# A change to a kernel

A Trainium2 kernel in raw Bass. Each change is traced through the code before it is run; then its result is given, and at the end why.

## The inputs

From the reference program:

~~~python
D_MODEL = 1024
BATCH = 1
SEQ = 256
DEPTH = 1
DEC_BATCH = 1
DEC_SEQ = 64
PAST_LEN = 256
CHUNK = 64
Q_BLOCK = 128
A_HEADS = 8
A_DH = 64
A_DV = 2 * A_DH
B_HEADS = 16
B_DH = 64
ROPE_THETA = 500000.0
ROPE_DIMS = A_DH // 4
N_GROUPS = 4
EXP_PER_GROUP = 8
N_EXPERTS = N_GROUPS * EXP_PER_GROUP
TOP_K = 2
D_EXPERT = 256
EPS = 1e-6
NEG_INF = -1e30
A_QW = 2 * A_HEADS * A_DH
A_KW = 2 * A_HEADS * A_DH
A_VW = A_HEADS * A_DV
B_W = B_HEADS * B_DH
IN_COLS = A_QW + A_KW + A_VW + 3 * B_W + 2 * D_MODEL
kernel_name = 'hybrid_diffattn_stickbreak_hmoe_stream_step'
_drawn_inputs = setup_inputs
def setup_inputs(seed: int = 0) -> dict:
    key = jax.random.key(seed)
    ks = jax.random.split(key, 32)
    f32 = jnp.float32
    def nrm(k, shape, scale):
        return jax.random.normal(k, shape, dtype=f32) * scale
    D = D_MODEL
    return {
        'x_prompt': nrm(ks[0], (BATCH, SEQ, D), 1.0),
        'x_sample': nrm(ks[1], (DEC_BATCH, DEC_SEQ, D), 1.0),
        'cache_a_k': nrm(ks[2], (DEPTH, DEC_BATCH, PAST_LEN, 2 * A_HEADS, A_DH), 1.0),
        'cache_a_v': nrm(ks[3], (DEPTH, DEC_BATCH, PAST_LEN, A_HEADS, A_DV), 1.0),
        'cache_b_k': nrm(ks[4], (DEPTH, DEC_BATCH, PAST_LEN, B_HEADS, B_DH), 1.0),
        'cache_b_v': nrm(ks[5], (DEPTH, DEC_BATCH, PAST_LEN, B_HEADS, B_DH), 1.0),
        'c_prompt': nrm(ks[6], (BATCH, D), 1.0),
        'c_sample': nrm(ks[7], (DEC_BATCH, D), 1.0),
        'norm1_g': 1.0 + nrm(ks[8], (DEPTH, D), 0.02),
        'norm2_g': 1.0 + nrm(ks[9], (DEPTH, D), 0.02),
        'w_ada': nrm(ks[10], (DEPTH, D, 6 * D), 0.5 * D ** -0.5),
        'b_ada': nrm(ks[11], (DEPTH, 6 * D), 0.02),
        'w_in': nrm(ks[12], (DEPTH, D, IN_COLS), D ** -0.5),
        'a_qnorm_g': 1.0 + nrm(ks[13], (DEPTH, A_DH), 0.02),
        'a_knorm_g': 1.0 + nrm(ks[14], (DEPTH, A_DH), 0.02),
        'a_lam_q1': nrm(ks[15], (DEPTH, A_DH), 0.1),
        'a_lam_k1': nrm(ks[16], (DEPTH, A_DH), 0.1),
        'a_lam_q2': nrm(ks[17], (DEPTH, A_DH), 0.1),
        'a_lam_k2': nrm(ks[18], (DEPTH, A_DH), 0.1),
        'a_subln_g': 1.0 + nrm(ks[19], (DEPTH, A_DV), 0.02),
        'w_oa': nrm(ks[20], (DEPTH, A_VW, D), A_VW ** -0.5),
        'w_ob': nrm(ks[21], (DEPTH, B_W, D), B_W ** -0.5),
        'w_out': nrm(ks[22], (DEPTH, D, D), D ** -0.5),
        'w_rg': nrm(ks[23], (DEPTH, D, N_GROUPS), D ** -0.5),
        'b_rg': nrm(ks[24], (DEPTH, N_GROUPS), 0.01),
        'w_re': nrm(ks[25], (DEPTH, D, N_EXPERTS), D ** -0.5),
        'b_re': nrm(ks[26], (DEPTH, N_EXPERTS), 0.01),
        'w1': nrm(ks[27], (DEPTH, N_EXPERTS, D, D_EXPERT), D ** -0.5),
        'w3': nrm(ks[28], (DEPTH, N_EXPERTS, D, D_EXPERT), D ** -0.5),
        'w2': nrm(ks[29], (DEPTH, N_EXPERTS, D_EXPERT, D), D_EXPERT ** -0.5),
    }
def setup_inputs(seed=0):
    import zlib
    import numpy as np
    out = dict(_drawn_inputs(seed))
    spreads = {}
    factors = {'cache_b_k': 7.11,
     'cache_b_v': 3.284,
     'norm1_g': 3.039,
     'norm2_g': 6.121,
     'a_qnorm_g': 8.0,
     'a_knorm_g': 2.926,
     'a_lam_q1': 7.977,
     'a_lam_k1': 8.0,
     'a_lam_q2': 8.0,
     'a_lam_k2': 8.0,
     'a_subln_g': 8.0,
     'b_rg': 8.0,
     'b_re': 8.0,
     'cache_a_k': 8.0,
     'cache_a_v': 8.0}
    for name, (base, spread) in spreads.items():
        noise = np.random.default_rng([zlib.crc32(name.encode()), seed]).standard_normal(out[name].shape)
        drawn = base * np.exp(spread * noise) if base else spread * noise
        out[name] = __import__('jax').numpy.asarray(drawn.astype(out[name].dtype))
    for name, factor in factors.items():
        out[name] = (out[name] * factor).astype(out[name].dtype)
    return out
~~~

## The kernel

This version passes the check below. Parts that the changes do not touch are left out, as marked.

~~~python
from contextlib import ExitStack
import numpy as np
import concourse.bass as bass
from concourse import mybir
P = 128
D = 1024
KD = D // P
SEQ, DEC, PAST = 256, 64, 256
TOK = SEQ + DEC
TILES = 3
PADDED = TILES * P
A_HEADS, B_PAIRS = 8, 8
GROUPS, PER_GROUP = 4, 8
EXPERTS = GROUPS * PER_GROUP
PAIRS = EXPERTS // 2
RING = 3
FE = 256
SLOTS = 64
MAX_ROUNDS = TOK // SLOTS
SENT = PAIRS - 2
HALF = D // 2
EPS = 1e-6
ADA_GROUP = (0, 0, 0, 1, 1, 1, 2, 3)
NEG = -1e30
NO_ROW = 1 << 16
LAM_INIT = 0.2
ADA_COLS = 256
UNIT = 3 * P
LATE = 0
MIX_COLS = 256
ALU = mybir.AluOpType
ACT = mybir.ActivationFunctionType
AX = mybir.AxisListType.X
# ... lines 34 to 37 left out
C_ID, C_TRI, C_LT, C_ROPEC, C_ROPES = 0, 128, 256, 384, 432
C_THR, C_W4, C_W8, C_ALL = 480, 485, 489, 497
L_SLOT, L_FOLD, L_ROW, L_COL, L_ALL = 0, 128, 164, 176, 304
# ... lines 41 to 46 left out
    half = 8
# ... lines 48 to 65 left out
SEQUENCES = ((0, slice(0, SEQ)), (1, slice(SEQ, TOK)))
PADDED_SEQUENCES = ((0, slice(0, SEQ)), (1, slice(SEQ, PADDED)))
def rows_of(t):
    return P if t < 2 else DEC
def build(nc, t_in, t_out):
    g = t_in
    ctx = ExitStack()
    with ctx:
        def sem(name):
            return ctx.enter_context(nc.semaphore(name))
        top = nc.sbuf_base
        end = top + nc.sbuf_bytes_remaining
        def place(name, shape, dt, at):
            assert at + 4 * int(np.prod(shape[1:])) <= end, name
            return nc.alloc_sbuf_tensor_at(name, shape, dt, offset=at)
        cursor = [(top + 31) // 32 * 32]
        def take(name, shape, dt=F32):
            at = cursor[0]
            cursor[0] += (4 * int(np.prod(shape[1:])) + 31) // 32 * 32
            return place(name, shape, dt, at)
# ... lines 86 to 88 left out
        before = cst[:, C_LT:C_LT + P]
# ... lines 90 to 183 left out
        g1b, gain2b, shift2b = (place(n, [P, 2, D], F32, b_end + 8 * D * j) for j, n in enumerate(("g1b", "gain2b", "shift2b")))
        ew = []
        cursor[0] = ew_at = raw_at - 2 * 4 * KD * FE
        for q in range(2 * RING):
            ew.append((take(f"e{q}_w1", [P, KD, FE]), take(f"e{q}_w3", [P, KD, FE]), take(f"e{q}_w2", [P, 2, D])))
        gaps = (ew[1][0], ew[2][0], ew[3][0])
        ring_pair = 2 * 4 * (2 * KD * FE + 2 * D)
        back_at = ew_at + (SENT - 1) % RING * ring_pair
        ya, yb, x_out = (place(n, [P, 5, HALF], F32, back_at + 20 * HALF * j) for j, n in enumerate(("ya", "yb", "x_out")))
# ... lines 193 to 207 left out
        cursor[0] = hT_at - 4 * KD * PADDED
        xgT = [take(f"xgT{j}", [P, KD, P]) for j in range(2)]
        sel = [place(f"sel{n}", [P, TOK], F32, cursor[0] - 8 * D + 4 * TOK * n) for n in range(2)]
        R = place("R", [P, 2 * TILES, P], F32, cursor[0] - 4 * D)
        hid = [take(f"hid{j}", [P, FE]) for j in range(2)]
        hidT = [take(f"hidT{j}", [P, 2, P]) for j in range(2)]
        assert cursor[0] <= hT_at
        cursor[0] = lam_at
        h_e = [take(f"h_e{j}", [P, FE]) for j in range(2)]
        late_cst = take("late_cst", [P, L_ALL])
        R_next = take("R_next", [P, TILES, P])
# ... lines 219 to 221 left out
        EV = place("EV", [P, 2 * TILES, 3, EXPERTS], F32, rw_at)
# ... lines 223 to 244 left out
        M = take("M", [P, TILES, EXPERTS])
# ... lines 246 to 250 left out
        ps = ctx.enter_context(nc.psum_tensor("ps", [P, 8, 512], F32))
        h2_dram = nc.dram_tensor("h2_rows", [PADDED, D], F32).ap()
        mod_dram = nc.dram_tensor("mod_rows", [2, 4 * D], F32).ap()
        y_dram = nc.dram_tensor("expert_rows", [1 + 2 * TOK, D], F32).ap()
# ... lines 255 to 297 left out
        e_Ta = sem("e_Ta"); e_Tb = sem("e_Tb"); e_xTa = sem("e_xTa"); e_xTv = sem("e_xTv")
        e_up = sem("e_up"); e_h = sem("e_h"); e_exp = sem("e_exp"); e_hid = sem("e_hid")
        e_hT = sem("e_hT"); e_hTc = sem("e_hTc")
        e_y = sem("e_y"); e_ya = sem("e_ya"); e_yv = sem("e_yv")
# ... lines 302 to 304 left out
        ADA_BANK = 1
        S_A, S_MIXA, S_B, S_MIXB, S_OUT = 0, 8, 16, 24, 32
        UNITS = S_OUT + 4
# ... lines 308 to 310 left out
        def f32(ap):
            return ap.bitcast(F32)
        def weights(j, width):
            if width == LATE:
                return w_hi_n[j][:], w_lo_n[j][:], raw_n[j][:]
            return w_hi[j][:, :, 0:width], w_lo[j][:, :, 0:width], raw[j][:, :, 0:width]
        def ring_count(r, p):
            return r * len(range(p % RING, PAIRS, RING)) + p // RING + 1
        block = ctx.enter_context(nc.Block())
        @block.sync
        def _(sp):
            sp.dma_start(vec_rows[64:72, :], g["c_prompt"].rearrange("a (k p) -> (a k) p", p=P)).then_inc(small_in, 16)
            sp.dma_start(vec_rows[72:80, :], g["c_sample"].rearrange("a (k p) -> (a k) p", p=P)).then_inc(small_in, 16)
            def load_unit(base, h, j):
                for n in range(3):
                    sp.dma_start(raw[j][:, :, n * P:(n + 1) * P],
                                 w_in3[:, :, bass.ds(base + n * D + h * P, P)]).then_inc(raw_loaded[j], 16)
            def load_first(k):
                sp.dma_start(ada_first[k][:], w_ada3[:, k, 0:2 * D]).then_inc(ada_in[ADA_GROUP[k]], 16)
            def load_late(h, n):
                if not (isinstance(h, int) and h == 0):
                    sp.wait_ge(late_used, 2 * h + n - 1)
                sp.dma_start(ada_late[n][:], w_ada3[:, :, bass.ds((8 + 2 * h + n) * ADA_COLS, ADA_COLS)]).then_inc(late_in[n], 16)
# ... lines 334 to 341 left out
            def load_prj(j, src, c, late=False):
                sp.dma_start(weights(j, LATE if late else MIX_COLS)[2], src[:, :, bass.ds(c * MIX_COLS, MIX_COLS)]).then_inc(raw_loaded[j], 48)
            def cache(kc, vc, ks, vs, h, s):
                sp.dma_start(kc[:], ks.rearrange("(t p) n -> p t n", p=P)[:, :, bass.ds(h * P, P)]).then_inc(s, 16)
                sp.dma_start(vc[:], vs.rearrange("(t p) n -> p t n", p=P)[:, :, bass.ds(h * P, P)]).then_inc(s, 16)
            def store(src_k, src_v, outs, h, s):
                kp, vp, kss, vss = outs
                for dst, src in ((kp, src_k), (vp, src_v)):
                    sp.dma_start(dst.rearrange("(t p) n -> p t n", p=P)[:, :, bass.ds(h * P, P)], src[:, 0:2, :]).then_inc(s, 16)
                for dst, src in ((kss, src_k), (vss, src_v)):
                    sp.dma_start(dst[:, bass.ds(h * P, P)], src[0:DEC, 2, :]).then_inc(s, 16)
            def a_cache_load(h, j, first):
                if not first:
                    sp.wait_ge(a_qkT, h - 1)
                    sp.wait_ge(a_pv, h - 1)
                cache(a_kc[j], a_vc[j], g["cache_a_k"], g["cache_a_v"], h, a_cache[j])
            def a_weights(h, j):
                sp.wait_ge(split_done, S_A + h + 1)
                sp.wait_ge(a_proj, 3 * h + 1)
                load_unit(0, h + 2, j)
            def a_store(h, j):
                sp.wait_ge(a_roped, h + 1)
                store(stage[j][:, :, P:2 * P], stage[j][:, :, 2 * P:3 * P],
                      [t_out[n] for n in ("a_k_prompt", "a_v_prompt", "a_k_sample", "a_v_sample")], h, a_stored[j])
# ... lines 366 to 396 left out
            def mix_loads(gate_col, prj, s0, c):
                for j in range(2):
                    units = sp.to_reg(s0 + 2 * c - 1 + j)
                    sp.wait_ge(small_in, 16)
                    sp.wait_ge(split_done, units)
                    load_prj(j, prj if j else w_in3[:, :, gate_col:gate_col + D], c, s0 == S_MIXB)
# ... lines 403 to 420 left out
            def b_store(p, j):
                sp.wait_ge(b_tk_out, p + 1)
                sp.wait_ge(b_v_out, p + 1)
                store(b_ktok[j][:], b_v[j][:],
                      [t_out[n] for n in ("b_k_prompt", "b_v_prompt", "b_k_sample", "b_v_sample")], p, b_stored[j])
            def load_gap(n):
                sp.dma_start(gaps[n][:], g["w1"].rearrange("e (p k) f -> e p k f", k=KD)[n + 1]).then_inc(w1_in[(n + 1) // 2], 16)
# ... lines 428 to 457 left out
            def load_up(r, p):
# ... lines 459 to 465 left out
                q, after = p % RING, sp.to_reg(PAIRS * r + max(p, 2))
                for w, name, landed, used in ((0, "w1", w1_in, e_up), (1, "w3", w3_in, e_h)):
                    sp.wait_ge(small_in, 16)
                    sp.wait_ge(used, after)
                    if w == 0 and p == 1:
                        continue
                    for ks in (slice(0, KD // 2), slice(KD // 2, KD)) if w and p == PAIRS - 1 else (slice(0, KD),):
                        for half in range(2):
                            sp.dma_start(ew[2 * q + half][w][:, ks, :],
                                         g[name].rearrange("e (p k) f -> e p k f", k=KD)[2 * p + half][:, ks, :]).then_inc(w3_late if w and ks.start else landed[q], 16)
                sp.free_register(after)
            def load_down(r, p):
                q, after = p % RING, sp.to_reg(PAIRS * r + max(p, 2))
                sp.wait_ge(small_in, 16)
                sp.wait_ge(e_y, after)
                for half in range(2):
                    sp.dma_start(ew[2 * q + half][2][:],
                                 g["w2"].rearrange("e (p m) d -> e p m d", m=2)[2 * p + half]).then_inc(w2_in[q], 16)
                sp.free_register(after)
# ... lines 485 to 490 left out
                def whole(t):
                    for n, dst in enumerate((ya, yb)):
                        first = 1 + n * TOK + t * P
                        sp.dma_start(dst[:, 2 * t:2 * t + 2, :].rearrange("p b n -> p (b n)"), y_dram[first:first + P]).then_inc(back[t], 16)
# ... lines 495 to 502 left out
            def load_first_pair(r):
                def piece(half, w):
                    name, landed = (("w1", w1_in), ("w3", w3_in), ("w2", w2_in))[w]
                    src = (g[name].rearrange("e (p m) d -> e p m d", m=2) if w == 2 else
                           g[name].rearrange("e (p k) f -> e p k f", k=KD))[half]
                    sp.dma_start(ew[half][w][:], src).then_inc(landed[0], 16)
                after = sp.to_reg(PAIRS * r + 2)
                sp.wait_ge(x_o, 8)
                sp.wait_ge(e_h, after)
                sp.wait_ge(e_y, after)
                again = sp.to_reg(r * 1)
# ... lines 514 to 563 left out
        def _(pe):
            def bank(b):
                return ps[:, b, :]
            def mm3(out, lhs_hi, lhs_lo, rhs_hi, rhs_lo, first, last):
                nc.tensor.matmul(out, lhs_hi, rhs_hi, start=first, stop=False, skip_group_check=True)
                nc.tensor.matmul(out, lhs_hi, rhs_lo, start=False, stop=False, skip_group_check=True)
                return nc.tensor.matmul(out, lhs_lo, rhs_hi, start=False, stop=last, skip_group_check=True)
            def mm(out, lhs, rhs, first, last=True):
                return nc.tensor.matmul(out, lhs, rhs, start=first, stop=last, skip_group_check=True)
            for s in (e_up, e_up, e_h, e_h, e_y, e_y, e_hT, e_hT):
                pe.nop().then_inc(s, 1)
            pe.wait_ge(c_scaled, 2)
            nc.tensor.transpose(ps[:, 0, 0:80], vec_rows[:], ident[0:80, 0:80]).then_inc(col_T, 1)
            pe.wait_ge(vec_ready, 1)
            def rows_to_columns(src, k, b):
                for t in range(TILES):
                    last = nc.tensor.transpose(ps[:, b, t * P:(t + 1) * P], src[:, t, k * P:(k + 1) * P], ident)
                return last
            def first_columns(ks):
                for k in ks:
                    pe.wait_ge(ada_in[ADA_GROUP[k]], 16 * ADA_GROUP.count(ADA_GROUP[k]))
                    for j in range(4):
                        last = mm(ps[32 * j:32 * j + 32, 7, :], c_cols[:, k, :], ada_first[k][:, j * 512:(j + 1) * 512],
                                  k == 0, k == KD - 1)
                    last.then_inc(ada_used, 1)
# ... lines 589 to 600 left out
            def ada_round(h):
                for n in range(2):
                    pe.wait_ge(late_in[n], 16 * (h - 2))
                for k in range(KD):
                    for b in range(4):
                        last = mm(ps[32 * b:32 * b + 32, ADA_BANK, 384:512], c_cols[:, k, :],
                                  ada_late[b // 2][:, k, b % 2 * P:(b % 2 + 1) * P], k == 0, k == KD - 1)
                        if k == KD - 1 and b % 2:
                            last.then_inc(late_used, 1)
            def mix_products(j, m, ks, late=False):
                rhs_hi, rhs_lo = ((hT_hi, hT_lo), (oT_hi, oT_lo))[j]
                sl = slice(m * P, (m + 1) * P)
                hi, lo, _ = weights(j, LATE if late else MIX_COLS)
                for k in ks:
                    last = mm3(ps[:, 2 * j + m, 0:TOK], hi[:, k, sl], lo[:, k, sl],
                               rhs_hi[:, k, 0:TOK], rhs_lo[:, k, 0:TOK], k == 0, k == KD - 1)
                return last
            def mix_part(c, s0, j, first, begun=0):
                done, used = ((x_g, x_e), (x_o, x_mix))[j]
                pe.wait_ge(split_done, s0 + 2 * c + j + 1)
                if not first:
                    pe.wait_ge(used, (0 if s0 == S_MIXA else 8) + 2 * c)
                mix_products(j, 0, range(begun, KD), s0 == S_MIXB)
                mix_products(j, 1, range(KD), s0 == S_MIXB).then_inc(done, 1)
            def gate(c, s0, first):
                mix_part(c, s0, 0, first)
            def mix(c, s0, first, begun=0):
                if not first:
                    gate(c, s0, False)
                mix_part(c, s0, 1, first, begun)
# ... lines 631 to 699 left out
                def out_T(l):
                    pe.wait_ge(a_on, l + 1)
                    for t in range(TILES):
                        last = nc.tensor.transpose(ps[:, 4, t * P:(t + 1) * P], o_n[:, t, :], ident)
                    last.then_inc(a_oT, 1)
# ... lines 705 to 886 left out
            def out_part(u, t, ks):
                b, sl = t + 3 * (u % 2), slice(t * P, min((t + 1) * P, TOK))
                for k in ks:
                    last = mm3(ps[0:rows_of(t), b, 0:MIX_COLS], mT_hi[:, k, sl], mT_lo[:, k, sl],
                               w_hi_n[u % 2][:, k, :], w_lo_n[u % 2][:, k, :], k == 0, k == KD - 1)
                return last
# ... lines 893 to 914 left out
            pe.wait_ge(router_in, 64)
            for part, sl in enumerate((slice(0, SEQ), slice(SEQ, PADDED))):
                if part:
                    pe.wait_ge(h2_Tv, 2)
                else:
                    pe.wait_ge(h2_Ta, 4)
                for k in range(0, KD, 2):
                    for half in range(2):
                        c = slice(64 * half, 64 * half + 64)
                        last = mm(ps[c, 4 + 2 * part, sl], rw[:, k + half, :], xnT[:, k + half, sl], k == 0, k == KD - 2)
                last.then_inc(r_half, 1)
            pe.wait_ge(late_moves, 144)
# ... lines 927 to 931 left out
            def keep_clock(n):
                for _ in range(n):
                    mm(ps[:, 2, 0:PADDED], ident, xnT[:, 0, :], True)
# ... lines 935 to 943 left out
            def slot_table(r, rows_at):
                for n in range(2):
                    built = pe.to_reg(2 * r + n + 1)
                    pe.wait_ge(r_rows, 1)
                    pe.wait_ge(r_slot, built)
                    for t in range(TILES):
                        rows = rows_of(t)
                        last = mm(ps[:, 7, 0:3 * EXPERTS], rows_at[n][0:rows, t, :],
                                  EV[0:rows, 3 * n + t, :, :].rearrange("p a e -> p (a e)"), n == 0 and t == 0)
                    pe.free_register(built)
                    last.then_inc(tab_out, 1)
            slot_table(0, (R[:, 0:3, :], R[:, 3:6, :]))
            keep_clock(4)
            pe.wait_ge(rounds_ready, 1)
            rounds = pe.value_load(rnd_i[0:1, 0:1], min_val=1, max_val=MAX_ROUNDS)
            def gather_T(r, p):
                rows, n1 = pe.to_reg(16 * ring_count(r, p)), pe.to_reg(PAIRS * r + p + 1)
                pe.wait_ge(rounds_ready, 1)
                pe.wait_ge(gathered[p % RING], rows)
                pe.wait_ge(e_xTa, n1)
                for k in range(4):
                    last = nc.tensor.transpose(ps[:, 0, k * P:(k + 1) * P], xg[p % RING][:, k:D:KD], ident)
                last.then_inc(e_Ta, 1)
                pe.wait_ge(e_xTv, n1)
                for k in range(4, KD):
                    last = nc.tensor.transpose(ps[:, 1, (k - 4) * P:(k - 3) * P], xg[p % RING][:, k:D:KD], ident)
                last.then_inc(e_Tb, 1)
                pe.free_register(rows)
                pe.free_register(n1)
            def hidden(r, p):
                j, q = p % 2, p % RING
                loaded, n1, n2 = (pe.to_reg(v) for v in (32 * ring_count(r, p), PAIRS * r + p + 1, PAIRS * r + p + 2))
                pe.wait_ge(rounds_ready, 1)
                pe.wait_ge(w1_in[q], loaded)
                pe.wait_ge(e_xTa, n2)
                pe.wait_ge(e_xTv, n2)
                pe.wait_ge(e_hid, n1)
                last_pair = p == PAIRS - 1
                for w in range(2):
                    for k in range(KD):
                        if w and (k == 0 or last_pair and k == KD // 2):
                            gate = pe.to_reg(32 * (r + 1) if k else 32 * ring_count(r, p))
                            pe.wait_ge(rounds_ready, 1)
                            pe.wait_ge(w3_late if k else w3_in[q], gate)
                            pe.free_register(gate)
                        for half in range(2):
                            c = slice(SLOTS * half, SLOTS * (half + 1))
                            last = mm(ps[c, 2 + j, w * FE:(w + 1) * FE], xgT[j][:, k, c], ew[2 * q + half][w][:, k, :],
                                      w == 0 and k == 0, k == KD - 1)
                    last.then_inc((e_up, e_h)[w], 1)
                for v in (loaded, n1, n2):
                    pe.free_register(v)
            def hid_T(r, p):
                j = p % 2
                n1, n3 = pe.to_reg(PAIRS * r + p + 1), pe.to_reg(PAIRS * r + p + 3)
                pe.wait_ge(rounds_ready, 1)
                pe.wait_ge(e_hid, n3)
                pe.wait_ge(e_hTc, n1)
                for m in range(2):
                    last = nc.tensor.transpose(ps[:, 4, m * P:(m + 1) * P], hid[j][:, m:FE:2], ident)
                last.then_inc(e_hT, 1)
                pe.free_register(n1)
                pe.free_register(n3)
            def down(r, p):
                j, q = p % 2, p % RING
                loaded, n1, n2, n3 = (pe.to_reg(v) for v in (32 * ring_count(r, p), PAIRS * r + p + 1, PAIRS * r + p + 2,
                                                             SENT * r + min(p, SENT) + 1))
                pe.wait_ge(rounds_ready, 1)
                pe.wait_ge(w2_in[q], loaded)
                pe.wait_ge(e_hTc, n2)
                pe.wait_ge(e_ya, n3)
                pe.wait_ge(e_yv, n1)
                b = 3 if p == PAIRS - 1 else 5
                for part in range(2):
                    for m in range(2):
                        for half in range(2):
                            c = slice(SLOTS * half, SLOTS * (half + 1))
                            last = mm(ps[c, b + part, :], hidT[j][:, m, c], ew[2 * q + half][2][:, m, part * 512:(part + 1) * 512],
                                      m == 0, m == 1)
                last.then_inc(e_y, 1)
                for v in (loaded, n1, n2, n3):
                    pe.free_register(v)
            def rows_made(r, count):
                made = pe.to_reg(5 * r + count)
                pe.wait_ge(rounds_ready, 1)
                pe.wait_ge(oh_in, made)
                pe.free_register(made)
            def x_rows(t):
                for half in range(2):
                    if t < 2:
                        mm(ps[:, (0, 5)[t] + half, :], ident, x_sb[:, t, half * HALF:(half + 1) * HALF], True, False)
                if t == 2:
                    mm(ps[:, 2, :], ident, x_sb[:, 2, 0:HALF], True, False)
            def pair_rows(r, n, t):
                if n == 0:
                    rows_made(r, 2)
# ... lines 1040 to 1081 left out
        def _(act):
            A = nc.scalar.activation
# ... lines 1084 to 1092 left out
            def root(dst, tmp, src, n, done):
                A(tmp, src, ACT.Ln, bias=eps[:, 0:1], scale=1.0 / n)
                act.drain()
                A(dst, tmp, ACT.Exp, scale=-0.5).then_inc(done, 1)
            def norm_rows(scratch):
                for t in range(TILES):
                    A(scratch[:, t, :], x_sb[:, t, :], ACT.Square, accum_out=stat[:, t:t + 1])
                act.drain()
                root(rstd[:], stat_ln[:], stat[:], D, n_rstd)
            def norm_out():
                for k in range(0, KD, 2):
                    act.wait_ge(n_T, k + 1)
                    A(xnT[:, k, :], ps[:, k, 0:PADDED], ACT.Copy).then_inc(n_out_a, 1)
# ... lines 1106 to 1114 left out
            def split(j, loaded, used, width=UNIT):
                if loaded is None:
                    act.wait_ge(unit0_in, 48)
                else:
                    act.wait_ge(raw_loaded[j], loaded - 48 * (1 - j))
                if used is not None:
                    act.wait_ge(*used)
                hi, _, whole = weights(j, width)
                A(hi, whole, ACT.Copy).then_inc(split_hi, 1)
            def split_first(j, loaded, used, width):
                act.wait_ge(raw_loaded[j], loaded - 48 * (1 - j))
                if used is not None:
                    act.wait_ge(*used)
                A(w_hi[j][:, 0:KD // 2, 0:width], raw[j][:, 0:KD // 2, 0:width], ACT.Copy).then_inc(split_half, 1)
            def split_second(j, width):
                A(w_hi[j][:, KD // 2:KD, 0:width], raw[j][:, KD // 2:KD, 0:width], ACT.Copy).then_inc(split_hi, 1)
# ... lines 1131 to 1191 left out
                def out_hi(l):
                    act.wait_ge(a_oT, l + 1)
                    A(oT_hi[:, bass.ds(l, 1), :].rearrange("p a n -> p (a n)"), ps[:, 4, 0:TOK], ACT.Copy,
                      scale=subln[:, 0:1]).then_inc(a_ohi, 1)
# ... lines 1196 to 1236 left out
            def mix(c, s0, n0, next_loaded, first, last=False):
# ... lines 1238 to 1246 left out
                if next_loaded is not None:
                    if n0 or not first:
                        split(0, next_loaded, (x_g, n0 + c + 1), LATE if n0 else MIX_COLS)
                    if not last:
# ... lines 1251 to 1299 left out
            b_iteration(0, 0, True, False, False, 48 * 9)
            act.wait_ge(modT_step, 1)
            A(modT[:], ps[0:32, 4, 0:2 * P], ACT.Copy).then_inc(modT_step, 1)
            b_iteration(1, 1, True, True, False, 48 * 10)
            with act.Fori(1, 3) as i:
                for j in range(2):
                    b_iteration(2 * i + j, j, True, True, True, 48 * (i + 9 + j))
            b_iteration(6, 0, True, True, True, 48 * 12)
            b_iteration(7, 1, True, True, True, 48 * 13)
            b_iteration(8, 0, False, True, True, 48 * 13)
            b_iteration(9, 1, False, False, True, None)
            act.wait_ge(b_stored[1], 4 * 64)
            mix(0, S_MIXB, 4, 48 * 14, True)
            with act.Fori(1, 3) as c:
                mix(c, S_MIXB, 4, 48 * (c + 14), False)
            mix(3, S_MIXB, 4, 48 * 17, False, True)
            split(0, 48 * 18, (o_done, 3), LATE)
            split(1, 48 * 18, (o_done, 6), LATE)
            for t in range(TILES):
                col = slice(t, t + 1)
                act.wait_ge(o_added, 10 + t)
                A(sqs[:, t, :], x_sb[:, t, :], ACT.Square, accum_out=stat[:, col])
                act.drain()
                root(rstd[:, col], stat_ln[:, col], stat[:, col], D, n_rstd)
            for t in range(2):
                for half, b in enumerate(((0, 1), (2, 6))[t]):
                    act.wait_ge(h2_T, 2 * t + half + 1)
                    A(xnT[:, 4 * half:4 * half + 4, t * P:(t + 1) * P], ps[:, b, :].rearrange("p (k c) -> p k c", k=4),
                      ACT.Copy).then_inc(h2_Ta, 1)
            act.wait_ge(router_in, 64)
            for part, sl in enumerate((slice(0, SEQ), slice(SEQ, PADDED))):
                act.wait_ge(r_half, part + 1)
                A(lgT[:, sl], ps[:, 4 + 2 * part, sl], ACT.Identity, bias=rb[:, 0:1]).then_inc(r_lgT, 1)
            act.wait_ge(r_arg, 1)
            A(lsub[:], lsub[:], ACT.Exp).then_inc(r_exp, 1)
            act.wait_ge(r_arg, 2)
            A(e2[:], e2[:], ACT.Exp).then_inc(r_exp, 1)
            A(x_sb[DEC:P, 2, 0:HALF], x_sb[0:DEC, 2, HALF:D], ACT.Copy)
            act.wait_ge(rounds_ready, 1)
            for s in (e_xTa, e_hTc, e_ya):
                act.nop().then_inc(s, 1)
            rounds = act.value_load(rnd_i[0:1, 0:1], min_val=1, max_val=MAX_ROUNDS)
            def columns_out(r, p):
                act.wait_ge(e_Ta, PAIRS * r + p + 1)
                act.wait_ge(e_h, PAIRS * r + p + 1)
                A(xgT[p % 2][:, 0:4, :], ps[:, 0, :].rearrange("p (k s) -> p k s", k=4), ACT.Copy).then_inc(e_xTa, 1)
            def expo(r, p):
                act.wait_ge(e_h, PAIRS * r + p + 3)
                act.wait_ge(e_hid, PAIRS * r + p + 1)
                A(h_e[p % 2][:], ps[:, 2 + p % 2, 0:FE], ACT.Exp, scale=-1.0).then_inc(e_exp, 1)
            def hid_out(r, p):
                act.wait_ge(e_hT, PAIRS * r + p + 3)
                act.wait_ge(e_y, PAIRS * r + p + 1)
                A(hidT[p % 2][:], ps[:, 4, 0:2 * P].rearrange("p (m s) -> p m s", m=2), ACT.Copy).then_inc(e_hTc, 1)
            def rows_out(r, p):
                act.wait_ge(e_y, PAIRS * r + p + 3)
                act.wait_ge(y_stored[p % 2], 16 * (SENT // 2 * r + p // 2 + 1))
                A(y_sb[p % 2][:, 0:512], ps[:, 5, :], ACT.Copy, scale=row_w[:, p:p + 1]).then_inc(e_ya, 1)
            with act.Fori(0, rounds) as r:
                act.wait_ge(tab_ready, r + 1)
                columns_out(r, 0)
                for p in range(PAIRS):
                    expo(r, p)
                    if p + 1 < PAIRS:
                        columns_out(r, p + 1)
                    if p and p < SENT:
                        rows_out(r, p - 1)
                    hid_out(r, p)
                    if p == SENT - 1:
                        rows_out(r, p)
        @block.vector
        def _(dve):
            V = nc.vector
            for _ in range(2):
                dve.nop().then_inc(y_done, 1)
            dve.wait_ge(c_scaled, 1)
            V.tensor_scalar(c_sig[64:80, :], c_sig[64:80, :], 1.0, None, ALU.add)
            dve.drain()
            V.reciprocal(c_sig[64:80, :], c_sig[64:80, :])
            dve.drain()
            V.tensor_tensor(vec_rows[64:80, :], vec_rows[64:80, :], c_sig[64:80, :], ALU.mult).then_inc(c_scaled, 1)
            dve.wait_ge(col_T, 1)
            V.tensor_copy(vec_cols[:], ps[:, 0, 0:80])
            V.memset(c_cols[:], 0.0)
            dve.drain()
            V.tensor_copy(c_cols[:, :, 0:2], vec_cols[:, 64:80].rearrange("p (s k) -> p k s", s=2)).then_inc(vec_ready, 1)
            dve.drain()
            def scale_rows(dst, n0):
                dve.wait_ge(n_rstd, n0)
                for t in range(TILES):
                    V.tensor_scalar(dst[:, t, :], x_sb[:, t, :], rstd[:, t:t + 1], None, ALU.mult).then_inc(n_scaled, 1)
            def norm_out():
                for k in range(1, KD, 2):
                    dve.wait_ge(n_T, k + 1)
                    V.tensor_copy(xnT[:, k, :], ps[:, 0 if k == KD - 1 else k, 0:PADDED]).then_inc(n_out_v, 1)
            def modulate(dst, src, k, gain, shift, sequences=SEQUENCES):
                for s, sl in sequences:
                    last = V.tensor_scalar(dst[:, k, sl], src[:, sl], gain[:, k, s:s + 1],
                                           mod[:, shift + k, s:s + 1], ALU.mult, ALU.add)
                return last
# ... lines 1400 to 1415 left out
            def split(s, j, width=UNIT):
                dve.wait_ge(split_hi, s + 1)
                hi, lo, whole = weights(j, width)
                V.tensor_tensor(lo, whole, f32(hi),
                                ALU.subtract).then_inc(split_done, 1)
            def split_part(s, j, nth, width, n):
                ks = slice(n * KD // 2, (n + 1) * KD // 2)
                if n == 0:
                    dve.wait_ge(split_half, nth)
                else:
                    dve.wait_ge(split_hi, s + 1)
                last = V.tensor_tensor(w_lo[j][:, ks, 0:width], raw[j][:, ks, 0:width], f32(w_hi[j][:, ks, 0:width]),
                                       ALU.subtract)
                if n:
                    last.then_inc(split_done, 1)
            def split_halves(s, j, nth, width):
                for n in range(2):
                    split_part(s, j, nth, width, n)
# ... lines 1434 to 1439 left out
            def first_full(t, half):
                for k in range(4 * half, 4 * half + 4):
                    last = V.tensor_scalar(h_full[:, k, t * P:(t + 1) * P], xnT[:, k, t * P:(t + 1) * P], gain1[:, k, 0:1],
                                           mod[:, k, 0:1], ALU.mult, ALU.add)
                last.then_inc(h_mod, 1)
            def first_low(t, half):
                ks, sl = slice(4 * half, 4 * half + 4), slice(t * P, (t + 1) * P)
                dve.wait_ge(h_hi, 2 * t + half + 1)
                V.tensor_tensor(hT_lo[:, ks, sl], h_full[:, ks, sl], f32(hT_hi[:, ks, sl]), ALU.subtract).then_inc(h_ready, 1)
# ... lines 1449 to 1473 left out
            def combine(parts, f):
                V.reciprocal(a_rec[:, :, parts[0][0]:parts[-1][0] + 1], a_sum[:, :, parts[0][0]:parts[-1][0] + 1])
                dve.drain()
                V.tensor_scalar(a_rec[:, 1, parts[0][0]:parts[-1][0] + 1], a_rec[:, 1, parts[0][0]:parts[-1][0] + 1],
                                neg_lam[:, 0:1], None, ALU.mult)
                for t, sl in parts:
                    V.tensor_scalar(amap[:, sl], probs[0][:, sl], a_rec[:, 0, t:t + 1], None, ALU.mult)
                dve.drain()
                for t, sl in parts:
                    last = V.scalar_tensor_tensor(amap[:, sl], probs[1][:, sl], a_rec[:, 1, t:t + 1], amap[:, sl],
                                                  ALU.mult, ALU.add)
                last.then_inc(a_comb, 1)
# ... lines 1486 to 1488 left out
                def sample_max():
                    dve.wait_ge(a_s[1], h - 1)
                    V.tensor_reduce(a_mx[:, :, 2:3], ps[:, 5:7, 0:320], AX, ALU.max)
                    dve.drain()
                    V.tensor_scalar(a_nmx[:, :, 2:3], a_mx[:, :, 2:3], -1.0, None, ALU.mult).then_inc(a_max[1], 1)
                def sample_map():
                    dve.wait_ge(a_exp[1], h - 1)
                    combine([(2, slice(384, 704))], 1)
                def prompt_map(n):
                    dve.wait_ge(a_exp[0], n)
                    combine([(0, slice(0, 128)), (1, slice(128, 384))], 0)
# ... lines 1500 to 1632 left out
            def second_rows(t):
                dve.wait_ge(late_moves, 144)
                dve.wait_ge(n_rstd, t + 2)
                V.scalar_tensor_tensor(h2tok[:, t, :], x_sb[:, t, :], rstd[:, t:t + 1], gain2b[:, t // 2, :], ALU.mult, ALU.mult)
                dve.drain()
                V.tensor_tensor(h2tok[:, t, :], h2tok[:, t, :], shift2b[:, t // 2, :], ALU.add).then_inc(h2_ready, 1)
# ... lines 1639 to 1655 left out
            def bc(a, n):
                return a.unsqueeze(len(a.shape)).broadcast_to(list(a.shape) + [n])
            def row(a, n):
                return cst[:, a:a + n].unsqueeze(1).broadcast_to([P, TILES, n])
            def tt(out, a, b, op):
                ins = V.tensor_tensor(out, a, b, op)
                dve.drain()
                return ins
            def red(out, a, op):
                ins = V.tensor_reduce(out, a, AX, op)
                dve.drain()
                return ins
# ... lines 1668 to 1699 left out
            V.reciprocal(pg[:], pgsum[:])
            dve.wait_ge(r_exp, 2)
            V.tensor_scalar(wsum[:], e2[:], 1.0, None, ALU.add)
            dve.drain()
            V.reciprocal(wsum[:], wsum[:])
            dve.drain()
            tt(w_tok[:, 0], pg[:], wsum[:], ALU.mult)
            tt(w_tok[:, 1], w_tok[:, 0], e2[:], ALU.mult)
            V.tensor_tensor(EV[:, :, 2, :], E1[:].rearrange("p n t e -> p (n t) e"),
                            bc(w_tok[:].rearrange("p n t -> p (n t)"), EXPERTS), ALU.mult)
            dve.wait_ge(r_log, 2)
            tt(rtmp[:], E1[:], ps[:, 0, 0:96].rearrange("p (t e) -> p t e", t=TILES).unsqueeze(1).broadcast_to([P, 2, TILES, EXPERTS]),
               ALU.mult)
            red(rk[:].rearrange("p (n t) -> p n t", n=2), rtmp[:], ALU.add)
            def slot_rows():
                dve.wait_ge(late_moves, 144)
                for n in range(2):
                    V.tensor_tensor(R[:, 3 * n:3 * n + 3, :], bc(rk[:, 3 * n:3 * n + 3], P),
                                    late_cst[:, L_SLOT:L_SLOT + P].unsqueeze(1).broadcast_to([P, TILES, P]),
                                    ALU.is_equal).then_inc(r_slot, 1)
            slot_rows()
            dve.wait_ge(r_log, 3)
            V.tensor_reduce(cnt[:], ps[:, 1, 0:EXPERTS], AX, ALU.max)
            dve.drain()
            V.tensor_scalar(thr[:], cst[:, C_THR:C_THR + MAX_ROUNDS], cnt[:, 0:1], None, ALU.is_lt)
            dve.drain()
            red(rnd[:], thr[:], ALU.add)
            V.tensor_copy(rnd_i[:], rnd[:])
            dve.drain()
            dve.nop().then_inc(rounds_ready, 1)
            for s in (e_hid, e_hid, e_xTv, e_yv):
                dve.nop().then_inc(s, 1)
            rounds = dve.value_load(rnd_i[0:1, 0:1], min_val=1, max_val=MAX_ROUNDS)
            def columns_out(r, p):
                dve.wait_ge(e_Tb, PAIRS * r + p + 1)
                dve.wait_ge(e_h, PAIRS * r + p + 1)
                V.tensor_copy(xgT[p % 2][:, 4:8, :], ps[:, 1, :].rearrange("p (k s) -> p k s", k=4)).then_inc(e_xTv, 1)
            def swiglu(r, p):
                j = p % 2
                dve.wait_ge(e_exp, PAIRS * r + p + 1)
                V.tensor_scalar(h_e[j][:], h_e[j][:], 1.0, None, ALU.add)
                dve.drain()
                V.reciprocal(h_e[j][:], h_e[j][:])
                dve.drain()
                dve.wait_ge(e_hT, PAIRS * r + p + 1)
                V.tensor_tensor(hid[j][:], h_e[j][:], ps[:, 2 + j, 0:FE], ALU.mult)
                dve.drain()
                V.tensor_tensor(hid[j][:], hid[j][:], ps[:, 2 + j, FE:2 * FE], ALU.mult).then_inc(e_hid, 1)
            def rows_out(r, p):
                dve.wait_ge(e_y, PAIRS * r + p + 3)
                dve.wait_ge(y_stored[p % 2], 16 * (SENT // 2 * r + p // 2 + 1))
                V.tensor_scalar(y_sb[p % 2][:, 512:1024], ps[:, 6, :], row_w[:, p:p + 1], None, ALU.mult).then_inc(e_yv, 1)
            def next_slots(r):
                V.tensor_scalar(rk[:], rk[:], -float(SLOTS), None, ALU.add)
                dve.drain()
                for n in range(2):
                    if n:
                        dve.wait_ge(tab_out, 2 * r + 3)
                    V.tensor_tensor(R_next[:], bc(rk[:, 3 * n:3 * n + 3], P),
                                    late_cst[:, L_SLOT:L_SLOT + P].unsqueeze(1).broadcast_to([P, TILES, P]),
                                    ALU.is_equal).then_inc(r_slot, 1)
            def select(n):
                for t in range(TILES):
                    w = rows_of(t)
                    V.tensor_scalar(sel[n][:, t * P:t * P + w], late_cst[:, L_COL:L_COL + w], tok[:, t, n:n + 1], None, ALU.is_equal)
            def gated(out, sequence, p, halves):
                b = 3 if p == PAIRS - 1 else 5
                def banks(a):
                    return a.rearrange("p (b n) -> p b n", b=2)[:, halves, :]
                return V.scalar_tensor_tensor(banks(out), ps[:, b + halves.start:b + halves.stop, :], row_w[:, p:p + 1],
                                              banks(g2b[:, sequence, :]), ALU.mult, ALU.mult)
            def columns_of(a, t):
                return a[:, 2 * t:2 * t + 2, :].rearrange("p b n -> p (b n)") if t < 2 else a[:, 4, :]
            def x_cols(t):
                return x_sb[:, t, :] if t < 2 else x_sb[:, 2, 0:HALF]
            def part(r, t):
                dve.wait_ge(back[t], (32 if t < 2 else 96) * (r + 1))
                V.tensor_tensor(columns_of(x_out, t), columns_of(ya, t), columns_of(yb, t), ALU.add)
                dve.drain()
                V.tensor_tensor(columns_of(x_out, t), columns_of(x_out, t), g2b[:, 0, :] if t < 2 else g2_fold[:], ALU.mult)
            added = (ps[:, 0:2, :], ps[:, 5:7, :], ps[:, 2, :])
            def shaped(a, t):
                return a.rearrange("p (b n) -> p b n", b=2) if t < 2 else a
            dve.wait_ge(g2_in, 16)
            with dve.Fori(0, rounds) as r:
                dve.wait_ge(tab_out, 2 * r + 2)
                for j in range(2):
                    dve.wait_ge(y_stored[j], 16 * (SENT // 2) * r + 16)
                owned = []
                for half in range(2):
                    c = slice(SLOTS * half, SLOTS * (half + 1))
                    own = ps[c, 7, 0:3 * EXPERTS].rearrange("s (a p two) -> s a p two", a=3, two=2)[:, :, :, half]
                    V.tensor_scalar(idx[c], own[:, 0:2, :], float(NO_ROW), None, ALU.add)
                    last = V.tensor_copy(row_w[c, :], own[:, 2, :])
                    owned.append((c, own))
                dve.drain()
                dve.nop().then_inc(tab_ready, 1)
                for c, own in owned:
                    for t in range(TILES):
                        V.tensor_scalar(tok[c, t, :], own[:, 0, SENT:PAIRS], float(NO_ROW - t * P), None, ALU.add)
                columns_out(r, 0)
                for p in range(PAIRS):
                    swiglu(r, p)
                    if p + 1 < PAIRS:
                        columns_out(r, p + 1)
                    if p and p < SENT:
                        rows_out(r, p - 1)
                    if p == SENT - 1:
                        rows_out(r, p)
                    if p == PAIRS // 2:
                        next_slots(r)
                    if p == SENT:
                        for n in range(2):
                            select(n)
                        dve.wait_ge(e_y, PAIRS * r + p + 3)
                        dve.wait_ge(y_stored[0], 16 * (SENT // 2) * (r + 1) + 16)
                        gated(y_sb[0][:], 0, p, slice(0, 2)).then_inc(oh_in, 1)
                        gated(xg[1][:], 1, p, slice(0, 2)).then_inc(oh_in, 1)
                        dve.drain()
                        dve.nop().then_inc(e_yv, 1)
                part(r, 0)
                dve.wait_ge(e_y, PAIRS * (r + 1) + 2)
                dve.wait_ge(y_stored[1], 16 * (SENT // 2) * (r + 1) + 16)
                for half in range(2):
                    gated(y_sb[1][:], 0, PAIRS - 1, slice(half, half + 1)).then_inc(oh_in, 1)
                gated(xg[2][:], 1, PAIRS - 1, slice(0, 2)).then_inc(oh_in, 1)
                dve.drain()
                dve.nop().then_inc(e_yv, 1)
                for t in (2, 1):
                    part(r, t)
                dve.drain()
                for n, t in enumerate((0, 2, 1)):
                    dve.wait_ge(oh_out, TILES * r + n + 1)
                    V.tensor_tensor(shaped(columns_of(x_out, t), t), added[t], shaped(columns_of(x_out, t), t), ALU.add).then_inc(y_done, 1)
                for t in range(TILES):
                    V.tensor_copy(shaped(x_cols(t), t), added[t])
                dve.drain()
        @block.gpsimd
        def _(pool):
            G = nc.gpsimd
            G.memset(rw[:], 0.0)
            G.memset(rb[:], 0.0)
            G.memset(ones[:], 1.0)
            G.memset(ones_neg[:], -1.0)
            G.memset(eps[:], EPS)
            pool.drain()
            G.memset(x_sb[DEC:P, 2, :], 0.0)
            pool.drain()
            G.memset(amap[:, 704:768], 0.0)
            pool.drain()
            pool.nop().then_inc(setup_done, 1)
            def rope(m, j, v_free):
                pool.wait_ge(a_scaled, m + 1)
                st = stage[j]
                G.tensor_tensor(st[:, :, 0:256], st[:, :, 0:256],
                                gqk[:].rearrange("p n c -> p (n c)").unsqueeze(1).broadcast_to([P, TILES, 256]), ALU.mult)
                pool.drain()
                x16 = st[:, :, 0:256].rearrange("p t (n c) -> p t n c", n=4)[:, :, :, 0:16]
                cos = cst[:, C_ROPEC:C_ROPEC + 48].rearrange("p (t c) -> p t c", t=TILES)
                sin = cst[:, C_ROPES:C_ROPES + 48].rearrange("p (t c) -> p t c", t=TILES)
                def over_heads(a, lo, hi):
                    return a[:, :, lo:hi].unsqueeze(2).broadcast_to([P, TILES, 4, hi - lo])
                G.tensor_tensor(rope_x[:], x16, over_heads(cos, 0, 16), ALU.mult)
                G.tensor_tensor(rope_y[:, :, :, 0:8], x16[:, :, :, 8:16], over_heads(sin, 0, 8), ALU.mult)
                G.tensor_tensor(rope_y[:, :, :, 8:16], x16[:, :, :, 0:8], over_heads(sin, 8, 16), ALU.mult)
                pool.drain()
                G.tensor_tensor(x16, rope_x[:], rope_y[:], ALU.add).then_inc(a_roped, 1)
                if v_free is not None:
                    before = pool.to_reg(v_free)
                    pool.wait_ge(setup_done, 1)
                    pool.wait_ge(a_pv, before)
                G.tensor_copy(v_keep[j][:], st[:, :, 256:384]).then_inc(a_vkept, 1)
                pool.drain()
            for n in range(3):
                pool.dma_start(raw[0][:, :, n * P:(n + 1) * P], w_in3[:, :, n * D:n * D + P]).then_inc(unit0_in, 16)
            pool.wait_ge(n_T, KD)
            for j in range(2):
                G.memset(stage[j][DEC:P, 2, :], 0.0)
            pool.drain()
            pool.nop().then_inc(setup_done, 1)
# ... lines 1880 to 1895 left out
            def causal(bufs, done):
                for hh in range(2):
                    blocks = bufs[0][:, hh, :].rearrange("p (u c) -> p u c", c=P)[:, 0:3:2, :]
                    G.affine_select(out=blocks, in_=blocks, pattern=[[0, 2], [1, P]], compare_op=ALU.is_gt, fill=0.0,
                                    base=0, channel_multiplier=-1)
                blocks = bufs[1][:, :, P:P + DEC]
                G.affine_select(out=blocks, in_=blocks, pattern=[[0, 2], [1, DEC]], compare_op=ALU.is_gt, fill=0.0,
                                base=0, channel_multiplier=-1).then_inc(done, 1)
# ... lines 1904 to 1931 left out
            def gather(r, p):
                if p >= RING:
                    n = pool.to_reg(PAIRS * r + p - RING + 1)
                    pool.wait_ge(setup_done, 1)
                    pool.wait_ge(e_Tb, n)
                    pool.free_register(n)
                G.indirect_dma_start(xg[p % RING][:], None, h2_dram,
                                     bass.IndirectOffsetOnAxis(ap=idx[:, 0, p:p + 1], axis=0),
                                     bounds_check=PADDED - 1, oob_is_err=False).then_inc(gathered[p % RING], 16)
            def scatter(r, p):
                j = p % 2
                n2, n3, before = (pool.to_reg(v) for v in (PAIRS * r + p + 2, SENT * r + p + 2, 16 * (SENT // 2 * r + p // 2 + 1 + j)))
                pool.wait_ge(setup_done, 1)
                pool.wait_ge(e_ya, n3)
                pool.wait_ge(e_yv, n2)
                pool.wait_ge(y_stored[1 - j], before)
                G.indirect_dma_start(y_dram, bass.IndirectOffsetOnAxis(ap=idx[:, 1, p:p + 1], axis=0),
                                     y_sb[j][:], None, bounds_check=2 * TOK, oob_is_err=False).then_inc(y_stored[j], 16)
                for v in (n2, n3, before):
                    pool.free_register(v)
# ... lines 1952 to 1962 left out
_SHAPES = (("y_prompt", (1, SEQ, D)), ("y_sample", (1, DEC, D)),
# ... lines 1964 to 1967 left out
def kernel(**inputs):
# ... lines 1969 to 1979 left out
    t_in = {name: nc.dram_tensor("in_" + name, a.shape, mybir.dt.from_np(a.dtype), kind="ExternalInput").ap()
            for name, a in arrays.items()}
    t_out = {name: nc.dram_tensor("out_" + name, (shape[-3] * shape[-2] * shape[-1] // D, D) if len(shape) == 5 else shape[1:],
# ... lines 1983 to 1987 left out
~~~

## The check

Each version is built for the chip and then run in the instruction-level simulator with its race detector on. The run must end, and the outputs must be finite and agree with the reference within bounds. A version can fail by a data race, a semaphore race, a deadlock, NaN or inf, wrong values, a read of memory that it has not written, or a refusal by the build. The simulator fills memory that was never written with NaN and refuses most reads of bytes that still belong to an earlier tile.

## Change 1, to the kernel above

~~~diff
--- before.py
+++ after.py
@@ -1344,7 +1344,7 @@
                 act.wait_ge(e_h, PAIRS * r + p + 1)
                 A(xgT[p % 2][:, 0:4, :], ps[:, 0, :].rearrange("p (k s) -> p k s", k=4), ACT.Copy).then_inc(e_xTa, 1)
             def expo(r, p):
-                act.wait_ge(e_h, PAIRS * r + p + 3)
+                act.wait_ge(e_up, PAIRS * r + p + 3)
                 act.wait_ge(e_hid, PAIRS * r + p + 1)
                 A(h_e[p % 2][:], ps[:, 2 + p % 2, 0:FE], ACT.Exp, scale=-1.0).then_inc(e_exp, 1)
             def hid_out(r, p):
@@ -1744,6 +1744,7 @@
                 dve.wait_ge(e_hT, PAIRS * r + p + 1)
                 V.tensor_tensor(hid[j][:], h_e[j][:], ps[:, 2 + j, 0:FE], ALU.mult)
                 dve.drain()
+                dve.wait_ge(e_h, PAIRS * r + p + 3)
                 V.tensor_tensor(hid[j][:], hid[j][:], ps[:, 2 + j, FE:2 * FE], ALU.mult).then_inc(e_hid, 1)
             def rows_out(r, p):
                 dve.wait_ge(e_y, PAIRS * r + p + 3)
@@ -1825,10 +1826,11 @@
                 gated(xg[2][:], 1, PAIRS - 1, slice(0, 2)).then_inc(oh_in, 1)
                 dve.drain()
                 dve.nop().then_inc(e_yv, 1)
-                for t in (2, 1):
-                    part(r, t)
-                dve.drain()
+                part(r, 2)
                 for n, t in enumerate((0, 2, 1)):
+                    if t == 2:
+                        part(r, 1)
+                        dve.drain()
                     dve.wait_ge(oh_out, TILES * r + n + 1)
                     V.tensor_tensor(shaped(columns_of(x_out, t), t), added[t], shaped(columns_of(x_out, t), t), ALU.add).then_inc(y_done, 1)
                 for t in range(TILES):
~~~

### Trace

1. Hunks in order.
 - Hunk 1, `expo`: the ScalarE wait moves from `e_h` to `e_up`, same count `PAIRS * r + p + 3`. It guards the read of `ps[:, 2 + p % 2, 0:FE]` (bank 2 or 3) and the write of `h_e`.
 - Hunk 2, `swiglu`: adds `dve.wait_ge(e_h, PAIRS * r + p + 3)` before the second multiply, which reads `ps[:, 2 + j, FE:2 * FE]`. The first multiply, on columns `0:FE`, stays above it.
 - Hunk 3, tail of the round on VectorE: `part(r, 1)` and the drain move inside the loop over `(0, 2, 1)`, ahead of the `t == 2` add. Touches `x_out`, `ya`, `yb`, `back`, `oh_out`, `y_done`.

2. Counts of `e_up` and `e_h`. TensorE opens with `for s in (e_up, e_up, e_h, e_h, ...)`, so each starts at 2. `hidden(r, p)` adds one to `e_up` on the last matmul of `w = 0` and one to `e_h` on the last of `w = 1`. For r=0, p=0, value 3 of `e_up` means the w1 product is complete; value 3 of `e_h` means the w3 product is too. p=1 gives 4, p=15 gives 18; round 1, p=0 gives 19. The threshold in the edited wait therefore names the intended pair. Both semaphores have increments from TensorE alone, and another waiter does not change a count. Semaphore arithmetic closes.

3. Values read by hunk 1: the w1 columns are final at `e_up`, because `w = 1` writes `w * FE:(w + 1) * FE` = 256:512. Its first matmul has `w == 0 and k == 0` false, so no bits are cleared and columns 0:256 keep their data. The numbers are right as far as addresses go.

4. Question: are TensorE and ScalarE now in one bank together? A bank holds 512 fp32, so columns 0:256 and 256:512 of `ps[:, 2 + j, :]` are both in bank 2+j. The Trainium skill's PSUM page says a TensorE write and a ScalarE read of one bank and quadrant collide even at disjoint columns, and asks for semaphores by bank × quadrant. The matmuls write `c` = 0:64 and 64:128, all four quadrants, and the Exp reads all 128 partitions.

5. Does any other wait order them? For r=0, p=0, after `e_up` = 3 TensorE goes on to w=1, gated only by `w3_in[q]`, then issues 8 × 2 matmuls into bank 2. Nothing there waits for `e_exp`. On ScalarE, `columns_out(r, 0)` waited for `e_h` 1, already met by the opening nops; `e_hid` in `expo` asks for 1, also met. So the Exp and those 16 matmuls are unordered. A late w3 load could hold TensorE back, but a DMA arrival is not an order against ScalarE.
 Middle trip, p=7: `columns_out(r, 7)` waited for `e_h` 8, pair 5; `expo` waits for `e_up` 10; pair 7's w3 matmuls are free in bank 3. At p=15, `w3_late` splits the w=1 run further, and the same gap stays. The old wait on `e_h` was what closed it.

6. Hunk 2 has the same question. The first multiply reads `ps[:, 2 + j, 0:FE]` after `e_exp` and `e_hT` (p+1, pair p-2), neither of which implies w=1 complete now that `e_exp` follows `e_up`. VectorE can thus also read bank 2+j under TensorE writes. The second multiply is covered by the new wait.

7. Reuse of bank 2+j: `hidden` waits `e_hid` ≥ `n1`, that is swiglu p-2, which ends after both reads; so the next pair does not overtake. `h_e` is rewritten only after `e_hid` p+1. Both close.

8. Hunk 3: the t=0 add uses `x_out[:, 0:2, :]`, written by `part(r, 0)`; the `dve.drain()` before the `e_yv` nop covers it. The t=2 add uses `x_out[:, 4, :]`, written by `part(r, 2)`, and the t=1 add uses `x_out[:, 2:4, :]`; the moved drain precedes both. The internal drain in `part` orders add before multiply. Could `part(r, 1)` block in its new spot? It waits `back[1]`, needed before the loop previously, so the wait only moves later. `read_back` and `pair_rows` are partly left out; the t=0 add comes earlier, so it cannot delay a `y_done` waiter by the printed lines.

9. Ranking: the bank conflict of step 5 is met first, in pair 0 of the first round, with VectorE's in step 6 following. No operand is illegal, and the values would be right if no access overlapped. Forecast: the race detector reports TensorE's w3 writes against ScalarE's Exp read in one PSUM bank.

Verdict before the run: it fails with a data race (chance of passing: 6 in 100).

### Result

The version failed with a data race.

~~~text
PsumBankConflict: PSUM bank conflict (core 0): Activation READ(ps) and the earlier PE WRITE(ps) both use PSUM bank 2, partitions 0-31, and nothing orders them: the earlier instruction is PE instruction #3105 and engine Activation is only synchronized with PE instructions through #3094.
Prior Instruction I-3439 :  PE Matmult out=[dt.float32@ps_set+1280:[[4096, 64], [1, 256]]] in=[dt.float32@e0_w3_161_set+1280:[[2048, 128], [1, 256]], dt.float32@xgT0_194_set+640:[[1024, 128], [1, 64]]] start_tensor_calc=False stop_tensor_calc=False tile_size=(128, 64) tile_position=(0, 0) 
Current Instruction I-5517 : ACT Activation wait:S[e_hid]>=R[Activation_tmp_5508] out=[dt.float32@h_e0_203_set:[[256, 128], [1, 256]]] in=[dt.float32@ps_set+1024:[[4096, 128], [1, 256]], 0, -1, 0] func=ActivationFunctionType.Exp  update:S[e_exp]++1
~~~

## Why change 1 failed

Another version passed the same check. Against the failing version:

~~~diff
--- before.py
+++ after.py
@@ -988,8 +988,9 @@
                             pe.free_register(gate)
                         for half in range(2):
                             c = slice(SLOTS * half, SLOTS * (half + 1))
-                            last = mm(ps[c, 2 + j, w * FE:(w + 1) * FE], xgT[j][:, k, c], ew[2 * q + half][w][:, k, :],
-                                      w == 0 and k == 0, k == KD - 1)
+                            b = 4 if w and last_pair else 2 + j
+                            last = mm(ps[c, b, w * FE:(w + 1) * FE], xgT[j][:, k, c], ew[2 * q + half][w][:, k, :],
+                                      (last_pair or w == 0) and k == 0, k == KD - 1)
                     last.then_inc((e_up, e_h)[w], 1)
                 for v in (loaded, n1, n2):
                     pe.free_register(v)
@@ -1344,7 +1345,7 @@
                 act.wait_ge(e_h, PAIRS * r + p + 1)
                 A(xgT[p % 2][:, 0:4, :], ps[:, 0, :].rearrange("p (k s) -> p k s", k=4), ACT.Copy).then_inc(e_xTa, 1)
             def expo(r, p):
-                act.wait_ge(e_up, PAIRS * r + p + 3)
+                act.wait_ge(e_up if p == PAIRS - 1 else e_h, PAIRS * r + p + 3)
                 act.wait_ge(e_hid, PAIRS * r + p + 1)
                 A(h_e[p % 2][:], ps[:, 2 + p % 2, 0:FE], ACT.Exp, scale=-1.0).then_inc(e_exp, 1)
             def hid_out(r, p):
@@ -1744,8 +1745,9 @@
                 dve.wait_ge(e_hT, PAIRS * r + p + 1)
                 V.tensor_tensor(hid[j][:], h_e[j][:], ps[:, 2 + j, 0:FE], ALU.mult)
                 dve.drain()
-                dve.wait_ge(e_h, PAIRS * r + p + 3)
-                V.tensor_tensor(hid[j][:], hid[j][:], ps[:, 2 + j, FE:2 * FE], ALU.mult).then_inc(e_hid, 1)
+                if p == PAIRS - 1:
+                    dve.wait_ge(e_h, PAIRS * r + p + 3)
+                V.tensor_tensor(hid[j][:], hid[j][:], ps[:, 4 if p == PAIRS - 1 else 2 + j, FE:2 * FE], ALU.mult).then_inc(e_hid, 1)
             def rows_out(r, p):
                 dve.wait_ge(e_y, PAIRS * r + p + 3)
                 dve.wait_ge(y_stored[p % 2], 16 * (SENT // 2 * r + p // 2 + 1))
~~~

Change 1 makes `expo` wait on `e_up`, which TensorE increments after the `w = 0` matmuls. TensorE then writes the `w = 1` product into `ps[c, 2 + j, w * FE:(w + 1) * FE]`, still bank 2 for pair 0. The Exp reads `ps[:, 2 + p % 2, 0:FE]`, the same bank, and no printed wait places those writes before or after it. The message names this pair: a matmul from `e0_w3` at `ps_set+1280` (bank 2, column 256) against the Exp at `ps_set+1024` (column 0). ScalarE is synchronized with TensorE only through #3094, and the matmul is #3105. In the passing kernel, `act.wait_ge(e_h, PAIRS * r + p + 3)` protected the read.

The rule is the PSUM skill page's and the message's: two engines may not use one bank and quadrant at once, disjoint columns included.

The repair is a cure. `expo` waits on `e_h` again except at the last pair, where `e_up` stays and the w3 product goes to bank 4, with its own start flag at `k == 0`; `swiglu` reads it there.

A run on a chip would be harmed if the accesses overlapped: the page reports error 1004 and wrong reads. Not run on a chip.

The trace in hindsight. The forecast was right. Step 5 decided it, after step 4 had placed both column ranges in one bank: `e_up` = 3 for pair 0, then 16 w3 matmuls with no wait on `e_exp`. The message confirms bank 2, TensorE and ScalarE. The VectorE read of step 6 was a second fault by the same rule, not run. The passing version does not have it: below the last pair `e_exp` now follows `e_h`, and at the last pair the w3 writes are in bank 4. The passing version keeps change 1's third hunk, so its run raises no objection to the order that step 8 closed.

To carry over. When a reader's wait is moved to an earlier semaphore of the same producer, check which PSUM bank the producer's next matmuls write, not only whether the columns being read are final.
